# Issue queues for the spill of the second feed-forward's hidden sums to DRAM

A Trainium2 kernel in Tile, reviewed for correctness before it was run.

## The reference

~~~python
import jax, jax.numpy as jnp
from jax import lax
import numpy as np
D_MODEL = 1024
BATCH = 1
SEQ = 512
DEPTH = 1
N_META = 16
D_FF = 2816
RET_HEADS = 4
RET_DK = 256
RET_DV = 512
RET_CHUNK = 128
ATT_HEADS = 8
ATT_DH = 128
IDX_HEADS = 8
IDX_DH = 64
TOPK_MAX = 256
DSA_QBLOCK = 32
ROPE_THETA = 10000.0
EPS = 1e-6
RET_QK = RET_HEADS * RET_DK
RET_V = RET_HEADS * RET_DV
ATT_W = ATT_HEADS * ATT_DH
IDX_Q = IDX_HEADS * IDX_DH
IN_SPLITS = (RET_QK, RET_QK, RET_V, RET_V, ATT_W, ATT_W, ATT_W, IDX_Q, IDX_DH, IDX_HEADS, D_MODEL, D_MODEL)
D_IN = sum(IN_SPLITS)
kernel_name = 'hybrid_retention_dsa_macaron'
def rmsnorm(x, g):
    xf = x.astype(jnp.float32)
    y = xf * lax.rsqrt(jnp.mean(xf * xf, axis=-1, keepdims=True) + EPS)
    return (y * g.astype(jnp.float32)).astype(x.dtype)
def rope(x, pos):
    d = x.shape[-1]
    inv_freq = ROPE_THETA ** (-jnp.arange(0, d, 2, dtype=jnp.float32) / d)
    ang = pos.astype(jnp.float32)[:, None] * inv_freq[None, :]
    cos = jnp.cos(ang)[:, None, :]
    sin = jnp.sin(ang)[:, None, :]
    xf = x.astype(jnp.float32)
    x1, x2 = xf[..., : d // 2], xf[..., d // 2:]
    return jnp.concatenate([x1 * cos - x2 * sin, x2 * cos + x1 * sin], axis=-1).astype(x.dtype)
def swiglu(u, w_gate, w_up, w_down):
    return (jax.nn.silu(u @ w_gate) * (u @ w_up)) @ w_down
def retention(q, k, v):
    out_dtype = v.dtype
    q, k, v = (a.astype(jnp.float32) for a in (q, k, v))
    B, H, T, _ = q.shape
    C = RET_CHUNK
    n = (T - N_META) // C
    log_g = jnp.log1p(-(2.0 ** (-5.0 - jnp.arange(H, dtype=jnp.float32))))
    def decay_matrix(c):
        i = jnp.arange(c, dtype=jnp.float32)
        diff = i[:, None] - i[None, :]
        return jnp.where(diff >= 0, jnp.exp(log_g[:, None, None] * jnp.maximum(diff, 0.0)), 0.0)
    qm, km, vm = q[:, :, :N_META], k[:, :, :N_META], v[:, :, :N_META]
    y_meta = jnp.einsum('bhqk,bhke->bhqe', jnp.einsum('bhqd,bhkd->bhqk', qm, km) * decay_matrix(N_META), vm)
    zeta_m = jnp.exp(log_g[:, None] * (N_META - 1.0 - jnp.arange(N_META, dtype=jnp.float32)))
    state0 = jnp.einsum('bhkd,bhke->bhde', km * zeta_m[..., None], vm)
    d_in = decay_matrix(C)
    pos_c = jnp.arange(C, dtype=jnp.float32)
    xi = jnp.exp(log_g[:, None] * (pos_c + 1.0))[..., None]
    zeta = jnp.exp(log_g[:, None] * (C - 1.0 - pos_c))[..., None]
    g_chunk = jnp.exp(log_g * C)[:, None, None]
    def to_chunks(a):
        return a[:, :, N_META:].reshape(B, H, n, C, a.shape[-1]).transpose(2, 0, 1, 3, 4)
    def step(state, qkv):
        qc, kc, vc = qkv
        inner = jnp.einsum('bhqk,bhke->bhqe', jnp.einsum('bhqd,bhkd->bhqk', qc, kc) * d_in, vc)
        cross = jnp.einsum('bhqd,bhde->bhqe', qc, state) * xi
        state = g_chunk * state + jnp.einsum('bhkd,bhke->bhde', kc * zeta, vc)
        return state, inner + cross
    _, y_chunks = lax.scan(step, state0, (to_chunks(q), to_chunks(k), to_chunks(v)))
    y_real = y_chunks.transpose(1, 2, 0, 3, 4).reshape(B, H, n * C, v.shape[-1])
    y = jnp.concatenate([y_meta, y_real], axis=2)
    y = y * lax.rsqrt(jnp.mean(y * y, axis=-1, keepdims=True) + EPS)
    return y.astype(out_dtype)
def dsa_attention(q, k, v, qi, ki, wi, k_top):
    B, T, H, dh = q.shape
    nb = -(-T // DSA_QBLOCK)
    t_pad = nb * DSA_QBLOCK
    pad = t_pad - T
    def blocks(a):
        a = jnp.pad(a, [(0, 0), (0, pad)] + [(0, 0)] * (a.ndim - 2))
        return a.reshape((B, nb, DSA_QBLOCK) + a.shape[2:]).swapaxes(0, 1)
    pos_blocks = jnp.arange(t_pad, dtype=jnp.int32).reshape(nb, DSA_QBLOCK)
    key_pos = jnp.arange(T, dtype=jnp.int32)
    meta_pos = jnp.arange(N_META, dtype=jnp.int32)
    k_meta, v_meta = k[:, :N_META], v[:, :N_META]
    scale = ATT_DH ** -0.5
    idx_scale = (IDX_DH ** -0.5) * (IDX_HEADS ** -0.5)
    gather = jax.vmap(lambda a, i: a[i])
    def one_block(args):
        qb, qib, wib, tq = args
        rel = jax.nn.relu(jnp.einsum('bqhd,bsd->bqhs', qib, ki))
        score = jnp.einsum('bqh,bqhs->bqs', wib, rel).astype(jnp.float32) * idx_scale
        admissible = (key_pos[None, :] >= N_META) & (key_pos[None, :] <= tq[:, None])
        score = jnp.where(admissible[None], score, -jnp.inf)
        _, sel = lax.top_k(score, k_top)
        sel_ok = (sel >= N_META) & (sel <= tq[None, :, None])
        k_sel = gather(k, sel)
        v_sel = gather(v, sel)
        s_meta = jnp.einsum('bqhd,bmhd->bhqm', qb, k_meta).astype(jnp.float32) * scale
        s_meta = jnp.where((meta_pos[None, :] <= tq[:, None])[None, None], s_meta, -jnp.inf)
        s_sel = jnp.einsum('bqhd,bqkhd->bhqk', qb, k_sel).astype(jnp.float32) * scale
        s_sel = jnp.where(sel_ok[:, None], s_sel, -jnp.inf)
        p = jax.nn.softmax(jnp.concatenate([s_meta, s_sel], axis=-1), axis=-1).astype(v.dtype)
        return (jnp.einsum('bhqm,bmhd->bqhd', p[..., :N_META], v_meta)
                + jnp.einsum('bhqk,bqkhd->bqhd', p[..., N_META:], v_sel))
    out = lax.map(one_block, (blocks(q), blocks(qi), blocks(wi), pos_blocks))
    return out.swapaxes(0, 1).reshape(B, t_pad, H, dh)[:, :T]
def hybrid_mixer(u, pos, k_top, w_in, w_ret_out, w_att_out, w_mix_out):
    B, T, _ = u.shape
    proj = u @ w_in
    offs = [int(o) for o in np.cumsum(IN_SPLITS)[:-1]]
    rq, rk, rv, rg, aq, ak, av, iq, ik, iw, g_ret, g_att = jnp.split(proj, offs, axis=-1)
    rq = rope(rq.reshape(B, T, RET_HEADS, RET_DK), pos)
    rk = rope(rk.reshape(B, T, RET_HEADS, RET_DK), pos) * (RET_DK ** -0.5)
    rv = rv.reshape(B, T, RET_HEADS, RET_DV)
    yr = retention(rq.transpose(0, 2, 1, 3), rk.transpose(0, 2, 1, 3), rv.transpose(0, 2, 1, 3))
    yr = yr.transpose(0, 2, 1, 3).reshape(B, T, RET_V)
    yr = (jax.nn.silu(rg) * yr) @ w_ret_out
    aq = rope(aq.reshape(B, T, ATT_HEADS, ATT_DH), pos)
    ak = rope(ak.reshape(B, T, ATT_HEADS, ATT_DH), pos)
    av = av.reshape(B, T, ATT_HEADS, ATT_DH)
    iq = rope(iq.reshape(B, T, IDX_HEADS, IDX_DH), pos)
    ik = rope(ik.reshape(B, T, 1, IDX_DH), pos)[:, :, 0]
    ya = dsa_attention(aq, ak, av, iq, ik, iw, k_top).reshape(B, T, ATT_W) @ w_att_out
    merged = jax.nn.sigmoid(g_ret) * yr + jax.nn.sigmoid(g_att) * ya
    return merged @ w_mix_out
def setup_inputs(seed: int = 0) -> dict:
    key = jax.random.key(seed)
    ks = jax.random.split(key, 16)
    f32 = jnp.float32
    def dense(k, fan_in, fan_out):
        return jax.random.normal(k, (DEPTH, fan_in, fan_out), f32) * fan_in ** -0.5
    def gain(k, shape):
        return 1.0 + 0.02 * jax.random.normal(k, shape, f32)
    return {
        'x': jax.random.normal(ks[0], (BATCH, SEQ, D_MODEL), f32),
        'meta_tokens': jax.random.normal(ks[1], (N_META, D_MODEL), f32),
        'ffn1_norm': gain(ks[2], (DEPTH, D_MODEL)),
        'ffn1_w_gate': dense(ks[3], D_MODEL, D_FF),
        'ffn1_w_up': dense(ks[4], D_MODEL, D_FF),
        'ffn1_w_down': dense(ks[5], D_FF, D_MODEL),
        'mix_norm': gain(ks[6], (DEPTH, D_MODEL)),
        'w_in': dense(ks[7], D_MODEL, D_IN),
        'w_ret_out': dense(ks[8], RET_V, D_MODEL),
        'w_att_out': dense(ks[9], ATT_W, D_MODEL),
        'w_mix_out': dense(ks[10], D_MODEL, D_MODEL),
        'ffn2_norm': gain(ks[11], (DEPTH, D_MODEL)),
        'ffn2_w_gate': dense(ks[12], D_MODEL, D_FF),
        'ffn2_w_up': dense(ks[13], D_MODEL, D_FF),
        'ffn2_w_down': dense(ks[14], D_FF, D_MODEL),
        'final_norm': gain(ks[15], (D_MODEL,)),
    }
def reference(x, meta_tokens, ffn1_norm, ffn1_w_gate, ffn1_w_up, ffn1_w_down, mix_norm, w_in, w_ret_out, w_att_out, w_mix_out, ffn2_norm, ffn2_w_gate, ffn2_w_up, ffn2_w_down, final_norm):
    B, L, D = x.shape
    k_top = min(TOPK_MAX, L // 4)
    meta = jnp.broadcast_to(meta_tokens.astype(x.dtype)[None], (B, N_META, D))
    h = jnp.concatenate([meta, x], axis=1)
    pos = jnp.arange(h.shape[1], dtype=jnp.int32)
    for l in range(DEPTH):
        h = h + 0.5 * swiglu(rmsnorm(h, ffn1_norm[l]), ffn1_w_gate[l], ffn1_w_up[l], ffn1_w_down[l])
        h = h + hybrid_mixer(rmsnorm(h, mix_norm[l]), pos, k_top, w_in[l], w_ret_out[l], w_att_out[l], w_mix_out[l])
        h = h + 0.5 * swiglu(rmsnorm(h, ffn2_norm[l]), ffn2_w_gate[l], ffn2_w_up[l], ffn2_w_down[l])
    y = rmsnorm(h, final_norm)
    return y[:, N_META:]
_drawn_inputs = setup_inputs
def setup_inputs(seed=0):
    import zlib
    import numpy as np
    out = dict(_drawn_inputs(seed))
    spreads = {}
    factors = {'ffn1_norm': 5.001, 'mix_norm': 3.563, 'ffn2_norm': 7.467, 'final_norm': 2.86}
    for name, (base, spread) in spreads.items():
        noise = np.random.default_rng([zlib.crc32(name.encode()), seed]).standard_normal(out[name].shape)
        drawn = base * np.exp(spread * noise) if base else spread * noise
        out[name] = __import__('jax').numpy.asarray(drawn.astype(out[name].dtype))
    for name, factor in factors.items():
        out[name] = (out[name] * factor).astype(out[name].dtype)
    return out
~~~

## The kernel before

This version passed the check below.

Parts that the change does not touch are left out, as marked.

~~~python
import math
from contextlib import ExitStack
import numpy as np
import concourse.bass as bass
import concourse.tile as tile
from concourse import mybir
from concourse.masks import make_identity
from concourse._compat import with_exitstack
F32 = mybir.dt.float32
F32R = mybir.dt.float32r
AF = mybir.ActivationFunctionType
ALU = mybir.AluOpType
PSUM = bass.MemoryType.PSUM
DRAM = bass.MemoryType.DRAM
P = 128
D = 1024
KD = D // P
S = 512
NM = 16
T = S + NM
TX = 576
WPAD = 64
TH = T // 2
XO = 48
FF = 2816
NF = FF // P
RH = 4
DK = 256
DV = 512
AH = 8
DH = 128
IH = 8
ID = 64
TOPK = 128
EPS = 1e-6
NEG = -1.0e30
MARK = -3.0e38
OFF_RQ, OFF_RK, OFF_RV, OFF_RG = 0, 1024, 2048, 4096
OFF_AQ, OFF_AK, OFF_AV = 6144, 7168, 8192
OFF_IQ, OFF_IK, OFF_GR, OFF_GA = 9216, 9728, 9800, 10824
KQ = [0, 112, 240, 256, 496]
UB = 240
UW = 768
def _constants():
    pos = np.arange(T, dtype=np.float32)
    rope = np.zeros((3, 2, P, T), np.float32)
    for i, d in enumerate((64, 128, 256)):
# ... lines 48 to 51 left out
        cos = np.tile(np.cos(ang), (reps, 1))
        sin = np.tile(np.sin(ang), (reps, 1))
# ... lines 54 to 68 left out
def kernel_body(ctx: ExitStack, tc: tile.TileContext, x, meta, g1, wg1, wu1, wd1, gm,
# ... lines 70 to 77 left out
    def pool(name, bufs=1, space=None, side=None):
# ... lines 79 to 81 left out
        return tc.tile_pool(name=name, bufs=bufs, reuse_waits="tile", **kw)
    cpool = ctx.enter_context(tc.tile_pool(name="cpool", bufs=1))
    xpool = ctx.enter_context(tc.tile_pool(name="xpool", bufs=1))
    wpool = ctx.enter_context(tc.tile_pool(name="wpool", bufs=2))
    dpool = ctx.enter_context(tc.tile_pool(name="dpool", bufs=1, space=DRAM))
    ident = cpool.tile([P, P], F32, name="ident")
    make_identity(nc, ident)
    ones = cpool.tile([P, 1], F32, name="ones")
    nc.gpsimd.memset(ones, 1.0)
    ones_r = cpool.tile([P, P], F32R, name="ones_r")
    nc.gpsimd.memset(ones_r.bitcast(F32), 1.0)
    mhalf = cpool.tile([P, 5], F32, name="mhalf")
    nc.gpsimd.memset(mhalf, -0.5)
    gains = cpool.tile([P, 3, KD], F32, name="gains")
# ... lines 96 to 103 left out
    def load_w(src, nk, n):
        raw = wpool.tile([P, 2048], F32, tag="raw", name="raw", bufs=2)
        v = raw[:, : nk * n].rearrange("p (k c) -> p k c", k=nk)
        nc.sync.dma_start(v, src.rearrange("(k p) c -> p k c", p=P))
        return v
    def split_w(v, eng=nc.vector):
        nk, n = v.shape[1], v.shape[2]
        hi = wpool.tile([P, 1024 + WPAD], F32R, tag="whi", name="whi", bufs=3)[:, w_at[0] :]
        lo = wpool.tile([P, 1024 + WPAD], F32R, tag="wlo", name="wlo", bufs=3)[:, w_at[0] :]
# ... lines 113 to 116 left out
    def mm3(outs, w, xs, nk, first=True, last=True, onto=False, between=()):
        wh, wl = w
        for k in range(nk):
# ... lines 120 to 122 left out
            xh, xl = xs(k)
            for i, (a, b) in enumerate(((wh, xh), (wh, xl), (wl, xh))):
                for o, sl in outs:
                    nc.tensor.matmul(o, a[:, k, :], b[:, sl], start=first and k == 0 and i == 0,
# ... lines 127 to 143 left out
    def new_x(k, at=0):
        h = xpool.tile([P, TX], F32R, tag=f"xh{k}", name=f"xh{k}")[:, at : at + T]
        l = xpool.tile([P, TX], F32R, tag=f"xl{k}", name=f"xl{k}")[:, at : at + T]
# ... lines 147 to 150 left out
    REAL = slice(NM, T)
    LATE = slice(NM + P, T)
    NL = S - P
# ... lines 154 to 157 left out
    def tmp():
        if tp.get("make"):
            return tp["make"]()
        return tp["pool"].tile([P, T], F32, tag="tmp", name="tmp", bufs=tp["bufs"])
    def rstd_steps(ssum, n, dim, dst, sp, psum):
        ends = [min(b * P, n - P) for b in range(-(-n // P))]
        nb = len(ends)
        col = psum()
        for b, t0 in enumerate(ends):
            nc.tensor.matmul(col[:, b : b + 1], ssum[:, t0 : t0 + P], ones, start=True, stop=True)
        yield from rstd_of(col, n, dim, dst, sp, psum, P - (n - S))
    def rstd_of(col, n, dim, dst, sp, psum, tail):
        nb = -(-n // P)
        ms = sp.tile([P, 5], F32, tag="ms", name="ms", bufs=2)
        nc.vector.tensor_scalar(ms[:, :nb], col[:, :nb], 1.0 / dim, EPS, ALU.mult, ALU.add)
        r = sp.tile([P, 5], F32, tag="rcol", name="rcol", bufs=2)
# ... lines 174 to 185 left out
        for c0 in range(0, n, S):
            cs = slice(c0, min(c0 + S, n))
            for i, part in enumerate((hi, lo)):
                nc.tensor.matmul(ps[:, cs], ones_r, part[:, cs], start=i == 0, stop=i == 1)
        nc.scalar.activation(dst, ps[:, :n], AF.Copy)
# ... lines 191 to 193 left out
    def add_square(h, ssum, first, tpool, n=T, bufs=2, eng=nc.gpsimd):
        if first:
            nc.scalar.activation(ssum[:, :n], h, AF.Square)
        else:
            sq = tpool.tile([P, wide(n)], F32, tag="sq", name="sq", bufs=bufs)
            nc.scalar.activation(sq[:, :n], h, AF.Square)
            eng.tensor_tensor(ssum[:, :n], ssum[:, :n], sq[:, :n], ALU.add)
    R = cpool.tile([P, T], F32, name="R", tag="R", bufs=2)
    late = {}
    ssum2 = cpool.tile([P, T], F32, name="ssum2", tag="ssum2")
    hd = dpool.tile([KD, P, S], F32, name="hd")
    vst = dpool.tile([6, P, 4, 4, P], F32, name="vst")
    vd = dpool.tile([6, 2, P, P], F32, name="vd")
    fq = dpool.tile([P, 4, S], F32, name="fq")
    fs = dpool.tile([P, 4, S], F32, name="fs")
    fk = dpool.tile([2, P, T], F32, name="fk")
    gd = dpool.tile([2 * KD, P, S], F32, name="gd")
    hx = dpool.tile([8, P, 9, S // 2], F32, name="hx")
    wx = dpool.tile([4, P, 9, S], F32, name="wx")
    hx1 = dpool.tile([8, P, 8, TH], F32, name="hx1")
    wx1 = dpool.tile([4, P, 8, S], F32, name="wx1")
    F0, F1 = 4, 20
    C1, C2 = slice(0, S), slice(S, D)
    wrows1, wrows = (w[F0 * P : f1 * P, :].rearrange("(k two p) c -> two p k c", two=2, p=P)
                     for w, f1 in ((wd1, F1), (wd2, NF)))
    BLOCK_SUMS = ((1, 2, 1, ALU.add), (2, 0, 2, ALU.subtract), (0, 1, 0, ALU.subtract), (3, 3, 0, ALU.subtract))
    BLOCKS = ((0, C1), (1, C2), (0, C2), (1, C1))
    def gap(p, n):
        nc.gpsimd.memset(p.tile([P, n], F32, tag=f"gap{n}", name="gap"), 0.0)
    gap(cpool, 8)
    xlast = cpool.tile([P, KD, 32], F32, name="xlast")
# ... lines 225 to 232 left out
    BUSY = {mybir.EngineType.PE, mybir.EngineType.Activation, mybir.EngineType.DVE}
    def steps_through(steps, ahead=None):
# ... lines 235 to 238 left out
        def upper(i):
            if i < len(steps):
# ... lines 241 to 246 left out
                hi, lo = (wpool.tile([P, 1024 + WPAD], F32R, tag=t, name=t, bufs=3)[:, at : at + n * c]
# ... lines 248 to 268 left out
    class Sevens:
# ... lines 270 to 273 left out
        def wsum(self):
            return self.sums.tile([P, 4 * self.n], F32, tag="wsum", name="wsum", bufs=2)
        def room(self, name):
            return self.rooms.tile([P, 4, self.th], F32, tag=name, name=name, bufs=2)
        def token_sums(self, p):
            self.tt = [p.tile([P, 2, 4, self.width], F32R, tag=f"t{c}", name=f"t{c}") for c in "hl"]
        def bank(self, name):
            return self.banks.tile([P, S], F32, tag="bank", name=name)
# ... lines 282 to 288 left out
        def hidden(self, f, src, which=(0, 1)):
            hid = self.hid
            if f not in hid:
                h, l = (self.hidp.tile([P, 2, self.width], F32R, tag=f"h{c}{f // 2 % 3}", name=f"h{c}")[:, :, : self.n]
# ... lines 293 to 297 left out
        def spare(self, c, name):
            return self.hidp.tile([P, 2, self.width], F32, tag=f"h{c}2", name=name)[:, :, : self.n]
# ... lines 300 to 334 left out
        def seven(self, src_w, f, take, soon=False):
# ... lines 336 to 339 left out
            def copy(name, ps):
                d[name] = self.rooms.tile([P, th], F32, tag=name, name=name, bufs=2)
# ... lines 342 to 428 left out
    def sm_tile(name):
        return mx["sm"].tile([P, S], F32, tag="sm", name=name)
    def mm_tile(name):
        return mx["mm"].tile([P, 1024], F32, tag="mm", name=name)
# ... lines 433 to 435 left out
    if True:
# ... lines 437 to 442 left out
        def pair_tile(name):
            i = mm_count[0]
            mm_count[0] += 1
            return mm_pools[i % len(mm_pools)].tile([P, 1024], F32, tag="mm", name=name)
        def bank(name):
            return banks.tile([P, S], F32, tag="bank", name=name)
        grow = [st_pool.tile([KD * n, P], F32, tag=f"grow{n}", name="grow") for n in (1, 2)]
        nc.scalar.dma_start(grow[0], g1.rearrange("(k p) -> k p", p=P))
        for i, g in enumerate((gm, g2)):
            nc.gpsimd.dma_start(grow[1][i * KD : (i + 1) * KD, :], g.rearrange("(k p) -> k p", p=P))
        def gains_in(i, n):
# ... lines 454 to 456 left out
        hall = fp.tile([P, 4352], F32, tag="hT", name="hT")
# ... lines 458 to 461 left out
        idle = st_pool.tile([P, 512], F32R, tag="idle", name="idle")
        nc.vector.memset(idle.bitcast(F32), 1.0)
        half = (slice(0, D // 2), slice(D // 2, D))
        xt = [st_pool.tile([n, D], F32, tag=f"xt{b}", name=f"xt{b}") for b, (_, n) in enumerate(bounds)]
        def load_x(b, cs):
            t0, n = bounds[b]
            if b == 0:
                nc.scalar.dma_start(xt[0][:NM, cs], meta[:, cs])
                nc.sync.dma_start(xt[0][NM:, cs], x[0 : P - NM, cs])
            else:
                nc.sync.dma_start(xt[b][:, cs], x[t0 - NM : t0 - NM + n, cs])
        def load_first(raw, i, ks):
            src = wg1[:, i * P : (i + 1) * P].rearrange("(k p) c -> p k c", p=P)
            nc.sync.dma_start(raw[:, ks], src[:, ks])
        first_raw = [wpool.tile([P, 2048], F32, tag="raw", name="raw", bufs=2)[:, : KD * P]
                     .rearrange("p (k c) -> p k c", k=KD) for _ in range(2)]
# ... lines 478 to 489 left out
        def turned(h, ks):
            hs = (slice(0, CUT0), slice(CUT0, T))[h]
            w = hs.stop - hs.start
            ps = bank("pst")
            for i, k in enumerate(ks):
                for b, (t0, rows) in enumerate(sides[h]):
                    c = i * w + b * P
                    nc.tensor.transpose(ps[:, c : c + rows], xt[2 * h + b][:, k * P : (k + 1) * P], ident[:rows, :rows])
# ... lines 498 to 512 left out
        def new_w():
            return [wpool.tile([P, 1024 + WPAD], F32R, tag=n, name=n, bufs=3)[:, w_at[0] : w_at[0] + 1024]
# ... lines 515 to 528 left out
        sums = fp.tile([P, 5], F32, tag="sums", name="sums")
        nc.gpsimd.memset(sums, 1.0)
        junk = st_pool.tile([P, D], F32, tag="junk", name="junk")
# ... lines 532 to 699 left out
        def finish(c, half):
# ... lines 701 to 703 left out
            def upper():
# ... lines 705 to 708 left out
                if not begins:
                    d["sq"] = sqp[0].tile([P, wide(TH)], F32, tag="sq", name="sq", bufs=4)[:, :TH]
# ... lines 711 to 724 left out
        def one_row(tag):
            return cpool.tile([P, T], F32, tag=tag, name="hraw", bufs=2 if tag == "R" else 1)
        def spill1(f, u):
            k = (f - F0) // 2
            all4 = hidp.tile([P, 2, TX], F32, tag=turn(room_tags), name="ts")[:, :, :T].rearrange("p a (b t) -> p a b t", b=2)
# ... lines 730 to 737 left out
        def in_order(*args):
            tc.keep_in_program_order(nc.sync.dma_start(*args))
        def pool_order(*args, **how):
            tc.keep_in_program_order(nc.gpsimd.dma_start(*args, **how))
# ... lines 742 to 747 left out
        def bring_first(k):
            t = hidp.tile([P, S], F32, tag="wq", name="wq")
# ... lines 750 to 769 left out
        def load_row(src, nk, n):
            v = unit["p"].tile([P, T], F32, tag="xr", name="raw", bufs=6)[:, : nk * n].rearrange("p (k c) -> p k c", k=nk)
            in_order(v, src.rearrange("(k p) c -> p k c", p=P))
            return v
        SPARE_W = {("Z", 2), ("U", 0), ("Y", 2), ("V", 0), ("W", 2), ("Q", 0)}
        FINISHED = {("U", 1): ((0, 0),), ("U", 2): ((1, 0),), ("Y", 0): ((2, 0),), ("Y", 1): ((3, 0),),
                    ("W", 0): ((4, 1),), ("W", 1): ((5, 1),), ("W", 2): ((6, 1),),
                    ("Q", 0): ((7, 1), (0, 1)), ("Q", 1): ((1, 1), (2, 1)), ("Q", 2): ((3, 1),)}
        def product1(tag, src, which, pool_of, taken, onto=None):
            steps, ws = [], []
            for j in range(4):
                d = {}
                def pre(j=j, d=d, ws=ws):
                    if j % 2 == 0:
                        t = unit["p"].tile([P, 2048], F32, tag="wr", name="raw", bufs=2) if (tag, j) in SPARE_W else \
                            wpool.tile([P, 2048], F32, tag="raw", name="raw", bufs=2)
# ... lines 786 to 789 left out
                    d["x"] = one_row(turn(raw_tags)) if first else unit["p"].tile([P, T], F32, tag="xr", name="raw", bufs=6)
                    in_order(d["x"].rearrange("p (k t) -> p k t", k=2), hx1[which, :, 2 * j : 2 * j + 2, :])
                def upper(d=d):
                    hi, lo = (wpool.tile([P, 1024 + WPAD], F32R, tag=t, name=t, bufs=3)[:, w_at[0] :][:, : 2 * S]
                              .rearrange("p (k c) -> p k c", k=2) for t in ("whi", "wlo"))
                    lower_w = in_two(d["w"], hi, lo)
                    xp = hidp.tile([P, 2, TX], F32R, tag=turn(part_tags), name="xp")[:, :, :T]
# ... lines 797 to 799 left out
                def run(w, lower, j=j, d=d):
                    if j == 0 and onto is None:
                        streams[tag] = [unit[pool_of].tile([P, S], F32, tag="bank", name=f"ps{tag}")[:, :TH] for _ in range(4)]
# ... lines 803 to 809 left out
                    for c in range(4):
                        for k in range(2):
                            for i, (a, m) in enumerate(((w[0], h), (w[0], l), (w[1], h))):
                                nc.tensor.matmul(pss[c], a[:, k, c * P : (c + 1) * P], m[:, k, :],
                                                 start=first and k == 0 and i == 0, stop=last and k == 1 and i == 2,
# ... lines 815 to 833 left out
        def begin_sums(c):
            if c == 0:
                late["R"] = cpool.tile([P, T], F32, name="R2", tag="R", bufs=2)
                late["s"] = cpool.tile([P, T], F32, name="ssum2", tag="ssum2")
# ... lines 838 to 846 left out
        steps = down(0, 4, keep_sums)
        for f in range(F0, NF, 2):
            steps += s1.pair_steps(f, False)
        n_busy = len(steps)
# ... lines 851 to 870 left out
        def room(name):
            return dv["pool"].tile([P, 1024], F32, tag="rm", name=name, bufs=4)
        def place(tag):
            return dv["pool"].tile([P, 4, S], F32, tag=tag, name=tag)
        def out_tile():
            return dv["pool"].tile([P, T], F32, tag="ev", name="ev", bufs=2)
# ... lines 877 to 969 left out
        def bring():
            hall_r = fp.tile([P, 4352], F32R, tag="hT", name="rqk")
            for at, c0, width, n in ((ret_k, 0, 576, T), (ret_q, 2304, S, S)):
                at.extend(tuple(hall_r[:, c0 + (2 * j + i) * width :][:, :n] for j in range(2)) for i in range(2))
            for i in range(2):
                nc.sync.dma_start(ret_k[i][0].bitcast(F32), fk[i])
                nc.sync.dma_start(ret_q[i][0].bitcast(F32), fs[:, 1 + i, :])
                tables.append(out_tile())
                nc.sync.dma_start(tables[i], rope[2, i])
        def rope_ops(at, cols):
            a, b = (p[0].bitcast(F32) for p in at)
# ... lines 981 to 999 left out
        class Values:
            PRODUCTS = [("11", "B11", "X"), ("12", "B21", "Z"), ("s2", "T2", "X"), ("s1", "T1", "Y"),
# ... lines 1002 to 1004 left out
            def load(self, n):
                r0, c0 = (int(n[1]) - 1) * 4 * P, self.c0 + (int(n[0]) - 1) * S
                t = self.q[n] = place(f"w{n}")
                for j in (0, 2):
                    rows = slice(r0 + j * P, r0 + (j + 2) * P)
                    nc.sync.dma_start(t[:, j : j + 2], w_in[rows, c0 : c0 + S].rearrange("(k p) c -> p k c", p=P))
            def sums(self, n, j):
                q = self.q
# ... lines 1013 to 1034 left out
            def last_tokens(self):
                ps = sm_tile("psvl")
                for i, qs in enumerate((("11", "12"), ("21", "22"))):
                    for k in range(KD):
                        for c in range(4):
# ... lines 1040 to 1050 left out
            def steps(self, nxt, beside):
# ... lines 1052 to 1054 left out
                def step(i):
# ... lines 1056 to 1060 left out
                    def run(w, lower):
# ... lines 1062 to 1067 left out
                        for t in range(2):
                            for k in range(2):
                                xh, xl = self.tokens(name, j + k, t)
                                for m, (a, b) in enumerate(((xh, w[0]), (xl, w[0]), (xh, w[1]))):
                                    nc.tensor.matmul(d[bank_][t], a, b[:, k, :], start=not onto and j + k + m == 0,
                                                     stop=j + k == 3 and m == 2, skip_group_check=onto)
# ... lines 1074 to 1167 left out
    def rope_tables(i, mp):
        c = mp.tile([P, T], F32, tag="cos", name="cos", bufs=1)
        s = mp.tile([P, T], F32, tag="sin", name="sin", bufs=1)
# ... lines 1171 to 1184 left out
    def index_steps():
# ... lines 1186 to 1190 left out
        for j in (3, 2, 1):
            n = P * (j + 1)
            for h0 in range(0, IH, 2):
                qh, ql = iqh[:, h0 // 2, :], iql[:, h0 // 2, :]
                qs = slice((j - 1) * P, j * P)
                pair = [sm_tile("pssc") for _ in range(2)]
                for i, (a, b) in enumerate(((qh, ikh), (qh, ikl), (ql, ikh))):
                    for ps, r in zip(pair, (0, 64)):
                        nc.tensor.matmul(ps[:, :n], a[r : r + 64, qs], b[r : r + 64, :n], start=i == 0, stop=i == 2)
                rels = [tmp() for _ in pair]
                for rel, ps in zip(rels, pair):
                    nc.scalar.activation(rel[:, :n], ps[:, :n], AF.Relu)
                for h, rel in enumerate(rels, h0):
                    nc.vector.scalar_tensor_tensor(
                        score[j], rel[:, :n], wt[:, j, h : h + 1],
                        caus[:, S - n :] if h == 0 else score[j], ALU.mult, ALU.add)
                yield
    def select_steps():
# ... lines 1209 to 1211 left out
        for j in (3, 2, 1):
            for _ in range(TOPK // 8):
                top = bp.tile([P, 8], F32, tag="top", name="top", bufs=2)
# ... lines 1215 to 1218 left out
    TR = 2 * 32 + NM
    def stacked(p, name, n):
        t = p.tile([P, n], F32R, tag=name, name=name)
# ... lines 1222 to 1247 left out
    def gate(cols, gp):
# ... lines 1249 to 1251 left out
        t = gp.tile([P, S], F32, tag="gate", name="gate", bufs=2)
# ... lines 1253 to 1260 left out
    def fetch_values(i, raw):
        nc.sync.dma_start(raw, vst[i].rearrange("p c b d -> p (c b d)"))
        return raw.rearrange("p (c t) -> p c t", c=4)
    def vraw():
        return vr["pool"].tile([P, 2048], F32, tag="vraw", name="vraw")
    if True:
        TT = nc.vector.tensor_tensor
        heads = [dict(t=[], sg=[], o=[]) for _ in range(RH)]
        def bring_index():
            new_decay(0)
            vr["parts"] = [rt.tile([P, 4, S], F32R, tag=f"vo{i}", name="vo") for i in range(2)]
            heads[0]["raw"] = [vr["parts"][1].bitcast(F32)[:, c, :] for c in range(4)]
            for c in range(4):
                nc.sync.dma_start(heads[0]["raw"][c], vst[0, :, c].rearrange("p b d -> p (b d)"))
            for g in range(2):
                js = slice(2 * g, 2 * g + 2)
                nc.sync.dma_start(ia[g], fq[:, js, :NL])
                for r in range(4):
                    o = r ^ 1
                    nc.gpsimd.dma_start(ib[g][32 * r : 32 * r + 32], fq[32 * o : 32 * o + 32, js, :NL])
            for i, t in enumerate((cosi, sini)):
                nc.sync.dma_start(t, rope[0, i, :, REAL])
            nc.gpsimd.dma_start(ka[:64, :S], fs[:64, 0, :])
            for r in range(2):
                nc.gpsimd.dma_start(kb_[32 * r : 32 * r + 32, :S], fs[32 * (1 - r) : 32 * (2 - r), 0, :])
            nc.gpsimd.dma_start(iw, fs[64 : 64 + IH, 0, :])
            place_tails(0)
            nc.sync.dma_start(caus, causal)
            for i, t in enumerate((cos, sin)):
                nc.sync.dma_start(t, rope[2, i])
        def index_turned(g):
            for t, tb in ((ia[g], cosi), (ib[g], sini)):
# ... lines 1293 to 1308 left out
        def new_decay(h):
            u = heads[h]["u"] = rt.tile([P, UW], F32, tag="u", name="u")
            nc.sync.dma_start(u, decay[h])
        def values_in(h):
            parts, raw = vr["parts"], heads[h]["raw"]
# ... lines 1314 to 1345 left out
        def decayed(h):
# ... lines 1347 to 1349 left out
            for kb in range(5):
# ... lines 1351 to 1354 left out
                for k in range(2):
                    for i, (a, b) in enumerate(((rk[k][0], rq[k][0]), (rk[k][0], rq[k][1]), (rk[k][1], rq[k][0]))):
                        nc.tensor.matmul(ps[:kn, :n], a[:, ks], b[:, KQ[kb] :],
                                         start=k == 0 and i == 0, stop=k == 1 and i == 2)
# ... lines 1359 to 1362 left out
                if kb < 4:
                    ph = rt.tile([P, wide(n)], F32R, tag=f"ph{kb}", name="ph")[:, :n]
                    pl = rt.tile([P, wide(n)], F32R, tag=f"pl{kb}", name="pl")[:, :n]
# ... lines 1366 to 1370 left out
        def weighted(ps, vb, prob):
            for kb in range(4):
                vh, vl = (part[:, kb * P : (kb + 1) * P] for part in vb[:2])
                ph, pl = prob[kb]
                for i, (a, b) in enumerate(((vh, ph), (vh, pl), (vl, ph))):
                    nc.tensor.matmul(ps[:, KQ[kb] :], a, b, start=kb == 0 and i == 0, stop=False)
            nc.tensor.matmul(ps[:, KQ[4] :], vb[2], tp["p"][:TR, :NM], start=False, stop=True)
        def weigh(h, c):
# ... lines 1379 to 1381 left out
            if c == 0:
                three = rt.tile([P, 3, S], F32, tag="three", name="three")
                d["ssum"], d["sq"], d["rn"] = (three[:, i, :] for i in range(3))
            if c % 2 == 0:
                d["to"] = rt.tile([P, 2, S], F32, tag="to", name="to", bufs=2)
# ... lines 1387 to 1393 left out
        def silu(h, ps):
            sg = rt.tile([P, S], F32, tag="sg", name="sg", bufs=4)
            nc.scalar.activation(sg, ps, AF.Silu)
            heads[h]["sg"].append(sg)
        def norm_sums(h):
# ... lines 1399 to 1402 left out
            ms = rt.tile([P, 5], F32, tag="ms", name="ms", bufs=2)
            nc.vector.tensor_scalar(ms[:, :4], col[:, :4], 1.0 / DV, EPS, ALU.mult, ALU.add)
            r = d["rcol"] = rt.tile([P, 5], F32, tag="rcol", name="rcol", bufs=2)
# ... lines 1406 to 1413 left out
        def norm_all(h):
            d = heads[h]
            ps = sm_tile("psn")
            for i, part in enumerate(d["diag"]):
                nc.tensor.matmul(ps, ones_r, part, start=i == 0, stop=i == 1)
            if h:
# ... lines 1420 to 1460 left out
        THREE = ((2, pair), (4, pair), (7, pair))
# ... lines 1462 to 1544 left out
        def outputs(h, beside):
            def step(i):
                def run(w, lower):
                    if h == 0 and i == 0:
                        ixs.close()
                        ap = accs.enter_context(pool("acc", 1, side="right"))
                        acc_r.extend(ap.tile([P, S], F32, tag=f"accr{c}", name=f"accr{c}") for c in range(KD))
# ... lines 1552 to 1559 left out
                    rounds = [(j, 0, 4) for j in range(2)] if i else [(j, k, k + 2) for k in (0, 2) for j in range(2)]
                    for n, (j, k0, k1) in enumerate(rounds):
                        ps = pss[j]
                        mm3([(ps, slice(0, S))], [t[:, k0:k1, j * P : (j + 1) * P] for t in w],
# ... lines 1564 to 1590 left out
        def attention_tables():
            hall_a = fp.tile([P, 4352], F32R, tag="hT", name="akq")
            for j, later in enumerate(("", "later ")):
                att[later + "k"] = [hall_a[:, (2 * j + i) * TX :][:, :T] for i in range(2)]
                att[later + "q"] = [hall_a[:, 4 * TX + (2 * j + i) * S :][:, :S] for i in range(2)]
            for i, t in enumerate(("cos", "sin")):
                att[t] = rtab.tile([P, T], F32, tag=t, name=t)
                nc.sync.dma_start(att[t], rope[1, i])
        def first_rope(ps, cols, n, parts):
            y = rope_swap(ps, att["cos"][:, cols], att["sin"][:, cols], 64, n, nc.vector)
            return in_two(y, *parts)
        def keep_gate(ps):
            t = rt.tile([P, S], F32, tag="sg", name="gate", bufs=4)
# ... lines 1604 to 1630 left out
        def beside_last(i):
# ... lines 1632 to 1636 left out
            if i == 2:
                for c, t in enumerate(last_gates, 2):
                    TT(acc_r[c], acc_r[c], t, ALU.mult)
            pick(2)
# ... lines 1641 to 1651 left out
        bias = [bp.tile([P, NM + P * (j + 1)], F32, tag=f"bias{j}", name=f"bias{j}") for j in range(4)]
        score = [None] + [bp.tile([P, P * (j + 1)], F32, tag=f"score{j}", name=f"score{j}") for j in range(1, 4)]
        caus = bp.tile([P, S], F32, tag="caus", name="caus")
# ... lines 1655 to 1659 left out
        cosi, sini = (ix.tile([P, S], F32, tag=t, name=t) for t in ("cos", "sin"))
        iw = ix.tile([IH, S], F32, tag="iw", name="iw")
        ikh = ix.tile([P, S], F32R, tag="ikh", name="ikh")
        ikl = ix.tile([P, S], F32R, tag="ikl", name="ikl")
        iqh, iql = (ix.tile([P, 4, NL], F32R, tag=f"iq{c}", name=f"iq{c}") for c in "hl")
        cos, sin = (rtab.tile([P, T], F32, tag=t, name=t) for t in ("cos", "sin"))
        gap(rtab, 32)
        wt = bp.tile([P, 4, IH], F32, tag="wt", name="wt")
# ... lines 1668 to 1672 left out
        ixs_at = [rt.tile([P, 2, S], F32, tag="to", name="ixs", bufs=2).rearrange("p a t -> p (a t)") for _ in range(2)]
        three = rt.tile([P, 3, S], F32, tag="three", name="ixs").rearrange("p a t -> p (a t)")
# ... lines 1675 to 1688 left out
    def gate_a(ps):
        mm3([(ps, REAL)], ga.next(), xs, KD)
        t = tp["pool"].tile([P, S], F32, tag="gate", name="gate", bufs=2)
# ... lines 1692 to 1694 left out
    def block_room(tag):
        if tag == "R":
            return cpool.tile([P, T], F32, tag="R", name="wq", bufs=2)[:, :S]
        if tag == "ssum2":
            return cpool.tile([P, T], F32, tag="ssum2", name="wq")[:, :S]
        return bp.tile([P, S], F32, tag=tag, name="wq")
    def bring_blocks(k):
        ts = []
        for tag, (half, cs) in zip(("R", "R", "ssum2", "score3"), BLOCKS):
            ts.append(block_room(tag))
            tc.keep_in_program_order(nc.sync.dma_start(ts[-1], wrows[half][:, k, cs]))
        return ts
    def block_sums(k, *ts):
        for i, (to, x, y, op) in enumerate(BLOCK_SUMS):
            tc.keep_in_program_order(nc.vector.tensor_tensor(ts[to], ts[x], ts[y], op))
            nc.sync.dma_start(wx[i, :, k, :], ts[to])
    def out_tile(ps):
        w = ao_cols.next()
# ... lines 1713 to 1717 left out
    with pool("ao") as ao:
        vo = [ao.tile([P, AH, S], F32R, tag=f"vo{i}", name="vo") for i in range(2)]
        ao_parts = [(vo[0][:, c, :], vo[1][:, c, :]) for c in range(AH)]
        with pool("at") as at:
# ... lines 1722 to 1725 left out
            for j in range(4):
                wj = min(P * (j + 2), T)
                pj = at.tile([P, wj], F32, tag=f"pj{j}", name=f"pj{j}")
# ... lines 1729 to 1754 left out
            def scores(q, k):
                for j in (2, 1, 0, 3):
# ... lines 1757 to 1762 left out
                    else:
                        outs, sv = halves(mm_tile("psS3"))
                    for i, (a, b) in enumerate(((q[0], k[0]), (q[0], k[1]), (q[1], k[0]))):
                        for o_, sl in outs:
                            nc.tensor.matmul(o_, a[:, qs], b[:, sl], start=i == 0, stop=i == 2)
                    s = tmp()
                    m = at.tile([P, 4], F32, tag="stat", name="stat", bufs=8)
# ... lines 1770 to 1776 left out
            def transpose_p():
                parts = []
                for kb in range(4):
# ... lines 1780 to 1785 left out
                    ph = at.tile([P, wide(n)], F32R, tag=f"pth{kb}", name="pth")[:, :n]
                    pl = at.tile([P, wide(n)], F32R, tag=f"ptl{kb}", name="ptl")[:, :n]
# ... lines 1788 to 1795 left out
            def wide_gate():
# ... lines 1797 to 1799 left out
                else:
                    t = gate_a(sm_tile("psga") if ga.at < 1 else mm_tile("psga")[:, :S])
                    nc.sync.dma_start(gd[KD + ga.at - 1], t)
            place_tails(4)
            with tc.manual_schedule(engines=BUSY):
                w = gr.next()
                t, t5 = (at.tile([P, S], F32, tag="gate", name="gate", bufs=2) for _ in range(2))
# ... lines 1807 to 1845 left out
        with pool("ou") as ou:
            tp.update(pool=ou, bufs=3)
            sa = []
            for c in range(2):
                t = ou.tile([P, S], F32, tag="gate", name="gate", bufs=1)
# ... lines 1851 to 1856 left out
            for c in range(KD):
# ... lines 1858 to 1863 left out
                if c < n_left:
                    t = ou.tile([P, S], F32, tag="sa", name="sa", bufs=3)
# ... lines 1866 to 1873 left out
                mh = mgp.tile([P, S], F32R, tag=f"mh{c}", name="mh")
                ml = mgp.tile([P, S], F32R, tag=f"ml{c}", name="ml")
# ... lines 1876 to 1888 left out
    hTok = [hpool.tile([P, D], F32, tag=f"hTok{b}", name=f"hTok{b}") for b in range(4)]
    ssum3 = hpool.tile([P, S], F32, tag="ssum3", name="ssum3")
    R3 = hpool.tile([P, S], F32, tag="R3", name="R3")
    s2 = Sevens(S, S, wg2, wu2)
    s2.sums = ctx.enter_context(pool("sums2", 1))
    with pool("om") as ou:
# ... lines 1895 to 1903 left out
        for c in range(KD):
            hc = ou.tile([P, S], F32, tag="hc", name="hc", bufs=4)
# ... lines 1906 to 1921 left out
        RS = slice(0, S)
# ... lines 1923 to 1938 left out
    R = R3
    mixps.close()
    with pool("hid2") as hidp, ExitStack() as later:
# ... lines 1942 to 1981 left out
        def products(ps, b, k, w, j, first, last, onto=False):
            h, l = s2.hid[k]
            bs = slice(b * P, (b + 1) * P)
            for i, (a, m) in enumerate(((h, w[0]), (h, w[1]), (l, w[0]))):
                nc.tensor.matmul(ps, a[:, bs], m[:, j, :], start=first and i == 0, stop=last and i == 2,
                                 skip_group_check=onto)
        def down(f0, nf, n, taken_by):
            d = {}
            steps = []
            for at in range(n):
                c, k0 = divmod(at * 2, nf)
                def pre(at=at, c=c, k0=k0):
                    if at % 2 == 0:
                        d["raw"] = wpool.tile([P, 2048], F32, tag="raw", name="raw", bufs=2).rearrange("p (k c) -> p k c", k=4)
                    d[at] = d["raw"][:, at % 2 * 2 : at % 2 * 2 + 2]
                    rows = slice((f0 + k0) * P, (f0 + k0 + 2) * P)
                    nc.sync.dma_start(d[at], wd2[rows, c * S : (c + 1) * S].rearrange("(k p) c -> p k c", p=P))
                def run(w, lower, c=c, k0=k0):
                    if k0 == 0:
# ... lines 2001 to 2017 left out
        def square_sum(b, i, cs):
            junk = fin["p"].tile([P, 512], F32, tag="junk", name="junk", bufs=2)
            nc.scalar.activation(junk[:, : cs.stop - cs.start], hTok[b][:, cs], AF.Square,
                                 accum_out=fin["sums"][:, b, i : i + 1])
        def mean(b, i, last):
            at = fin["sums"][:, b, i : i + 1]
            nc.vector.tensor_scalar(at, at, 1.0 / D, fin["sums"][:, b, i - 1 : i] if i else EPS, ALU.mult, ALU.add)
            if last:
                r = fin["p"].tile([P, 1], F32, tag="fr", name="fr", bufs=4)
# ... lines 2027 to 2030 left out
            nc.vector.tensor_tensor(h, h, fin["gfb"][:, cs], ALU.mult)
        def finish(b, i, cs, last=False):
            square_sum(b, i, cs)
            gain(b, cs)
            return mean(b, i, last)
        def leave(b, r):
            rows = slice(b * P, (b + 1) * P)
            nc.vector.tensor_scalar(hTok[b][:, :512], hTok[b][:, :512], r, None, ALU.mult)
            nc.sync.dma_start(out[rows, :512], hTok[b][:, :512])
            nc.scalar.activation(hTok[b][:, 512:], hTok[b][:, 512:], AF.Copy, scale=r)
            nc.scalar.dma_start(out[rows, 512:], hTok[b][:, 512:])
        room_tags, part_tags, raw_tags = ["hh2", "hl2"], ["hh0", "hl0", "hh2", "hl2"], [0, 1, 0, 2]
        def turn(tags):
            tags.append(tags.pop(0))
            return tags[-1]
        def spill(f, u):
            k = (f - F0) // 2
            ts = hidp.tile([P, 2, S], F32, tag=turn(room_tags), name="ts").rearrange("p a (b t) -> p (a b) t", b=2)
            for i, (a, b) in enumerate(((u[:, 1], u[:, 0]), (u[:, 3], ts[:, 0]), (u[:, 3], u[:, 1]), (u[:, 2], ts[:, 1]))):
                nc.gpsimd.tensor_tensor(ts[:, i], a, b, ALU.subtract)
            for i, t in enumerate((u, ts)):
                nc.gpsimd.dma_start(hx[4 * i : 4 * i + 4, :, k, :].rearrange("o p t -> p o t"), t)
        s2.spill = {f: (lambda u, f=f: spill(f, u)) for f in range(F0, NF, 2)}
        def part_raw():
            i = turn(raw_tags)
            if i == 0:
                return cpool.tile([P, T], F32, tag="R", name="hraw", bufs=2)[:, :S]
            if i == 1:
                return cpool.tile([P, T], F32, tag="ssum2", name="hraw")[:, :S]
            return hpool.tile([P, S], F32, tag="ssum3", name="hraw")
        streams, ahead, behind = {}, [4], []
        def product(tag, src, which, taken, onto=None):
            steps, ws = [], []
            for j in range(5):
                d = {"nk": 2 if j < 4 else 1}
                def pre(j=j, d=d, ws=ws):
                    late, nk = ahead[0] > 4, d["nk"]
                    ks = slice(2 * j, 2 * j + nk)
                    if j == 4:
                        ws.append(fin["p"].tile([P, S], F32, tag="wr1", name="raw", bufs=2).rearrange("p (k c) -> p k c", k=1))
                    elif j % 2 == 0:
                        t = fin["p"].tile([P, 2048], F32, tag="wr", name="raw", bufs=4) if late else \
                            wpool.tile([P, 2048], F32, tag="raw", name="raw", bufs=2)
                        ws.append(t.rearrange("p (k c) -> p k c", k=4))
                    d["w"] = ws[j // 2][:, j % 2 * 2 : j % 2 * 2 + nk]
                    nc.sync.dma_start(d["w"], src[:, ks, :])
                    x_at = fin["p"].tile([P, S], F32, tag="xr", name="hraw", bufs=8) if late else part_raw()
                    d["x"] = x_at[:, : nk * 2 * P]
                    nc.sync.dma_start(d["x"].rearrange("p (k t) -> p k t", k=nk), hx[which, :, ks, :])
                def upper(d=d):
                    nk = d["nk"]
                    hi, lo = (wpool.tile([P, 1024 + WPAD], F32R, tag=t, name=t, bufs=3)[:, w_at[0] :][:, : nk * S]
                              .rearrange("p (k c) -> p k c", k=nk) for t in ("whi", "wlo"))
                    lower_w = in_two(d["w"], hi, lo)
                    xp = hidp.tile([P, 2, S], F32R, tag=turn(part_tags), name="xp")[:, :, : nk * 2 * P]
# ... lines 2086 to 2103 left out
        def half_product(ps, d, w, b, first, last, onto, cs=slice(0, S)):
            h, l = (d["xp"][:, i, :, b * P : (b + 1) * P] for i in range(2))
            nk = d["nk"]
            for k in range(nk):
                for i, (a, m) in enumerate(((h, w[0]), (h, w[1]), (l, w[0]))):
                    nc.tensor.matmul(ps[:, cs], a[:, k, :], m[:, k, cs], start=first and k == 0 and i == 0,
                                     stop=last and k == nk - 1 and i == 2, skip_group_check=onto)
# ... lines 2111 to 2132 left out
        steps = down(0, 4, 4, keep)[0]
        for f in range(F0, NF, 2):
            steps += s2.pair_steps(f, False)
        n_busy = len(steps)
# ... lines 2137 to 2146 left out
        with tc.manual_schedule(engines=BUSY):
# ... lines 2148 to 2176 left out
            gfb = fin["gfb"] = fp.tile([P, D], F32, tag="gfb", name="gfb")
            nc.sync.dma_start(gfb, gf.partition_broadcast(P))
            fin["sums"] = fp.tile([P, 4, 4], F32, tag="sums", name="sums")
            ahead[0] = 8
# ... lines 2181 to 2195 left out
            for cs, at in zip(quarters, ats):
                add_sums(1, at, pss[1][:, cs])
            for i, at in enumerate(ats):
                square_sum(1, 1 + i, at)
            leave(0, r0)
# ... lines 2201 to 2208 left out
            nc.vector.tensor_scalar(a, a, r1, None, ALU.mult)
            nc.sync.dma_start(out[rows, ats[0]], a)
            nc.vector.scalar_tensor_tensor(b, b, r1, fin["gfb"][:, ats[1]], ALU.mult, ALU.mult)
            nc.sync.dma_start(out[rows, ats[1]], b)
_INS = ["x", "meta_tokens", "ffn1_norm", "ffn1_w_gate", "ffn1_w_up", "ffn1_w_down", "mix_norm", "w_in",
        "w_ret_out", "w_att_out", "w_mix_out", "ffn2_norm", "ffn2_w_gate", "ffn2_w_up", "ffn2_w_down",
        "final_norm"]
_OUTS = [((1, 512, 1024), "float32")]
def kernel(**inputs):
# ... lines 2218 to 2223 left out
    for name, a in given.items():
        arrays[f"in_{name}_dram"] = a
        args.append(nc.dram_tensor(f"in_{name}_dram", a.shape, mybir.dt.from_np(a.dtype), kind="ExternalInput").ap())
    for i, (shape, dtype) in enumerate(_OUTS):
        dt = mybir.dt.from_np(np.dtype(dtype))
        args.append(nc.dram_tensor(f"out_{i}_dram", shape, dt, kind="ExternalOutput").ap())
# ... lines 2230 to 2234 left out
~~~

## The change

In the second feed-forward, `spill(f, u)` writes the room `u` and four differences of it, `ts`, to the DRAM tile `hx`, and the block products read them back later. Until now both stores of every pair went out through the GpSimd queue. For the last pair the store of `u` now goes out on the sync queue, so it no longer shares GpSimd's queue with the store of `ts` and has the shorter start of hardware descriptor generation. The data, addresses and arithmetic stay as they were.

~~~diff
--- before.py
+++ after.py
@@ -2047,10 +2047,11 @@
             k = (f - F0) // 2
             ts = hidp.tile([P, 2, S], F32, tag=turn(room_tags), name="ts").rearrange("p a (b t) -> p (a b) t", b=2)
             for i, (a, b) in enumerate(((u[:, 1], u[:, 0]), (u[:, 3], ts[:, 0]), (u[:, 3], u[:, 1]), (u[:, 2], ts[:, 1]))):
                 nc.gpsimd.tensor_tensor(ts[:, i], a, b, ALU.subtract)
-            for i, t in enumerate((u, ts)):
-                nc.gpsimd.dma_start(hx[4 * i : 4 * i + 4, :, k, :].rearrange("o p t -> p o t"), t)
+            tos = [hx[4 * i : 4 * i + 4, :, k, :].rearrange("o p t -> p o t") for i in range(2)]
+            (nc.sync if f == NF - 2 else nc.gpsimd).dma_start(tos[0], u)
+            nc.gpsimd.dma_start(tos[1], ts)
         s2.spill = {f: (lambda u, f=f: spill(f, u)) for f in range(F0, NF, 2)}
         def part_raw():
             i = turn(raw_tags)
             if i == 0:
~~~

## The check

The check is the build for the chip, then a run in the instruction-level simulator with its race detector on. The run must end, and the outputs must be finite and agree with the reference within bounds. The ways it can end:

A. it passes
B. a data race: two accesses to the same memory (SBUF, PSUM or DRAM) that nothing orders, a PSUM bank conflict among them
C. a semaphore race: a wait that different increments can meet, or an increment or clear that is not ordered with a wait and can change what the wait sees
D. deadlock or hang: instructions wait on each other for ever, whether the build finds the cycle, the simulator stops, or the run times out
E. NaN or inf turns up in an output or on the way
F. wrong values: finite, but they differ from the reference by more than the check allows
G. a read of memory that was never written or still holds another tile's data, or an access out of bounds
H. the build refuses the kernel: no space, an operand or instruction that the hardware rules do not allow, or a check of the builder such as low-precision accumulation
I. the chip stops the program with an error

## The review, before the run

**Which trips change.** `NF = FF // P = 22` and `F0 = 4`, so `range(F0, NF, 2)` gives f = 4, 6, …, 20. `f == NF - 2` holds once, at f = 20, where `k = (20 - 4) // 2 = 8`. That is the last of the 9 planes of `hx = [8, P, 9, S // 2]`. The lambda binds `f=f`, so the test sees its own value. The other eight trips issue the same two DMAs as before, in the same order.

**Addresses and shapes.** `tos[0]` is `hx[0:4, :, k, :]` and `tos[1]` is `hx[4:8, :, k, :]`, both viewed as `p o t` = [128, 4, 256]. `u` is indexed `u[:, 0]` to `u[:, 3]`, and `room` makes `[P, 4, self.th]`. `ts` is `[P, 2, 512]` viewed as [128, 4, 256]. The pairing with `hx` is the old loop's, and the two ranges are disjoint.

**Legality on the sync queue.** The DMA skill page ("DMA: Bandwidth & Descriptors") keeps casts and accumulates for GpSimd. This store is neither. The room is F32 and `hx` is F32, and even a float32r source would be read as float32. There is no transpose. The store is 128 × 4 runs of 1 KiB, about 32 per engine over 16 engines, far below the 65,535 limit. The partition is dim 0 on the SBUF side.

**RAW through DRAM.** The reader is `nc.sync.dma_start(d["x"]..., hx[which, :, ks, :])`. Plane 8 is read only at j = 4, where `ks = slice(8, 9)`. Writer and reader may now share an issuing queue, which by itself orders nothing. `hx` is a `dpool` tile, so Tile tracks the overlap and makes the reader wait for the store's full completion. The kernel already relies on this in the same queue: `nc.sync.dma_start(wx[i, :, k, :], ts[to])` is later read by `nc.sync.dma_start(d["w"], src[:, ks, :])`. The program order of write and read is unchanged.

**Reuse of `u` and `ts`.** `u` is read by the GpSimd subtractions and by the sync store, and both are recorded as accessors. Its slot, or a later pool's tile over the same bytes, waits for both. The reads of `u` do not conflict with one another. `ts` keeps its GpSimd store and its `turn(room_tags)` rotation, with one turn per spill as before. `part_tags` and `raw_tags` are untouched.

**Queue order and deadlock.** This deserves the least trust. The sync queue is in order and also carries the weight and `x` loads, so a store that waits for the end of f = 20 can hold back loads behind it. A cycle would need `u`'s compute to depend on a load behind the store.

`BUSY` names PE, Activation and DVE only, so sync is still ordered by the scheduler. It places the store only after `u`'s producers have been placed. Any load that those producers need, directly or through DVE program order, is already in front.

The new store carries no `keep_in_program_order`, so it adds no fixed edge against the kept sync DMAs of earlier phases. Slot order per tag follows first writes. The moved DMA writes `hx`, a tile with its own tag and one allocation. Within each of the tags `raw`, `xr` and `wr` the first loads of the tiles keep their code order. The cost is at most a delay.

**Semaphores.** No wait or increment is written by hand; Tile assigns them for the hardware queue. No other code counts GpSimd DMAs.

**Numerics, PSUM, uninitialised reads.** No compute instruction changes. All 8 × 9 planes of `hx` are still written: o = 0..3 by `tos[0]`, o = 4..7 by `tos[1]`, for k = 0..8. No PSUM tile is touched.

**Left-out code.** The body of `Sevens` that builds `u` and the step order are hidden, but neither is altered. The remaining doubt is a schedule shift that exposes a hidden slot limit at build time.

Chances: A 0.92, B 0.02, C 0.01, D 0.03, E 0.00, F 0.005, G 0.005, H 0.01, I 0.00.

Forecast: A.

## The result

The version passed the check. It also gave the right result on a Trainium2 chip.

## An earlier try

An earlier version of this change produced NaN or inf:

~~~text
NonfiniteError: hx_89 has 32768 nan elements, 100%
~~~

From that version to this one:

~~~diff
--- before.py
+++ after.py
@@ -2043,22 +2043,19 @@
         def turn(tags):
             tags.append(tags.pop(0))
             return tags[-1]
         def spill(f, u):
             k = (f - F0) // 2
             ts = hidp.tile([P, 2, S], F32, tag=turn(room_tags), name="ts").rearrange("p a (b t) -> p (a b) t", b=2)
             for i, (a, b) in enumerate(((u[:, 1], u[:, 0]), (u[:, 3], ts[:, 0]), (u[:, 3], u[:, 1]), (u[:, 2], ts[:, 1]))):
                 nc.gpsimd.tensor_tensor(ts[:, i], a, b, ALU.subtract)
             tos = [hx[4 * i : 4 * i + 4, :, k, :].rearrange("o p t -> p o t") for i in range(2)]
-            if f == NF - 2:
-                s2.behind.append(lambda: nc.scalar.dma_start(tos[0], u))
-            else:
-                nc.gpsimd.dma_start(tos[0], u)
+            (nc.sync if f == NF - 2 else nc.gpsimd).dma_start(tos[0], u)
             nc.gpsimd.dma_start(tos[1], ts)
         s2.spill = {f: (lambda u, f=f: spill(f, u)) for f in range(F0, NF, 2)}
         def part_raw():
             i = turn(raw_tags)
             if i == 0:
                 return cpool.tile([P, T], F32, tag="R", name="hraw", bufs=2)[:, :S]
             if i == 1:
                 return cpool.tile([P, T], F32, tag="ssum2", name="hraw")[:, :S]
             return hpool.tile([P, S], F32, tag="ssum3", name="hraw")
~~~

## Why

**The store and its reader.** The decisive place is plane 8 of `hx`, the only plane whose store changed. With `NF = 22` and `F0 = 4`, `f == NF - 2` holds only at f = 20, where `k = (f - F0) // 2` is 8.

Planes 0 to 3 of `o` for that `k` are written by `(nc.sync if f == NF - 2 else nc.gpsimd).dma_start(tos[0], u)`. Those of them that are read back are read by `nc.sync.dma_start(d["x"].rearrange(...), hx[which, :, ks, :])` at j = 4, where `ks = slice(8, 9)`.

What orders the two is Tile's record of accesses to the tile `hx`, taken in the order in which the code issues them. The new line issues the store inside `spill`, where the old loop issued it. The store is still recorded first, so the load waits for it. Sharing the sync queue contributes nothing to this order: the Trainium skill's page "DMA: Bandwidth & Descriptors" says that neither one queue nor one engine orders two DMAs, only the full completion increment.

**What the earlier try shows.** It also moved only this store off GpSimd, but did so with `s2.behind.append(lambda: nc.scalar.dma_start(tos[0], u))`. That line issues no DMA in `spill`; it leaves the issue to whatever later runs the list.

The tool reported `hx_89 has 32768 nan elements, 100%`. One j = 4 load covers 128 partitions × 1 plane × 256 floats, which is 32768 elements. The count therefore fits a load of plane 8 for a single `which`, with none of it written, and the simulator fills unwritten memory with NaN.

If the lambda ran after the load had been issued in program order, Tile would see a read followed by a write and would make the store wait for the load. No dependency would then make the load wait for the store. If the lambda never ran, the load would see the same bytes. The code that drains `s2.behind` is left out, so the message does not tell these two apart.

Between the two versions the engine changed (scalar to sync) and so did the moment of issue. The moment is the likely cause: a plain `nc.scalar.dma_start` issued in `spill` would be recorded before the reader just as the sync one is. That form was not run.

**The source room.** `u` is read by the four GpSimd subtractions and by the store. All of them are issued inside `spill`, so any later reuse of its slot waits for each.

**Operand rules.** The store is F32 to F32 with no cast, accumulate or transpose, so nothing ties it to GpSimd. The SBUF side has its partitions in dim 0.

**Deadlock.** The sync store waits for f = 20's compute and may hold back sync loads behind it. `BUSY` lists PE, Activation and DVE, so the order of the sync queue is not fixed by that schedule. The build and the run ended, so no cycle exists in this arrangement. An order pinned with `tc.keep_in_program_order` on this store was not run.

**Not settled.** No timing is shown, so whether the move helps is unknown. Which `product` made the NaN load is not shown either.

## On a chip

The skill's DMA page says that on the chip two DMAs on one queue may finish out of step, so the store and load of plane 8 rest wholly on the completion wait. The result reported above covers this version: it was also right on a Trainium2 chip. No chip timing is shown.

## The review in hindsight

The forecast of A was right. The step that decided it is in the paragraph on the DRAM read: plane 8 is read only at j = 4, Tile makes the reader wait for the store, and "The program order of write and read is unchanged." The earlier try most likely fails on that very point: its store was not issued in `spill` at all, and its NaN count equals the size of the j = 4 load that the review singled out.

The review named the sync queue's order and deadlock as the place of least trust. The earlier try points instead at the moment when the store is issued, which the review did cover, in one sentence.

One small step was stated more firmly than the printed lines allow. The read of `wx` through `src[:, ks, :]` depends on which tile is passed as `src`, and the calls to `product` are left out. The conclusion does not depend on that comparison.

## What to carry to other kernels

When a store to a DRAM tile is moved, first check that it is still issued in program order before every load that is meant to read its data; for the wait that Tile builds, the engine that issues it matters less than that order. A store put into a list of deferred calls is recorded only when the call runs, and a load traced earlier gets no wait on it. Compare the element count in a NaN message with the shapes of the loads, since an exact match can name the load. Do not count on a shared queue to order a load after the store whose data it reads: the completion wait gives that order.
